# A change to a kernel

A Trainium2 kernel in raw Bass. Each change is traced through the code before it is run; then its result is given, and at the end why.

## The inputs

From the reference program:

~~~python
D_MODEL = 2048
BATCH = 1
SEQ = 256
DEPTH = 1
HEAD_DIM = 128
N_SB_HEADS = 8
N_DSA_HEADS = 8
N_IDX_HEADS = 16
IDX_DIM = 64
ROPE_THETA = 500000.0
ROPE_DIM = HEAD_DIM // 4
IDX_ROPE_DIM = IDX_DIM // 4
MAX_TOPK = 256
D_FF = 5632
CONV_WIDTH = 3
Q_BLOCK = 128
EPS = 1e-6
SB_W = N_SB_HEADS * HEAD_DIM
DSA_W = N_DSA_HEADS * HEAD_DIM
IDX_QW = N_IDX_HEADS * IDX_DIM
IN_SPLITS = (SB_W, SB_W, SB_W, DSA_W, DSA_W, DSA_W, IDX_QW, IDX_DIM, N_IDX_HEADS, D_MODEL, D_MODEL)
IN_COLS = sum(IN_SPLITS)
IN_OFFSETS = tuple(int(v) for v in np.cumsum(IN_SPLITS)[:-1])
kernel_name = "hybrid_stickbreak_dsa_convffn"
_drawn_inputs = setup_inputs
def setup_inputs(seed: int = 0) -> dict:
    key = jax.random.key(seed)
    ks = jax.random.split(key, 13)
    f32 = jnp.float32
    x = jax.random.normal(ks[0], (BATCH, SEQ, D_MODEL), f32)
    positions = jnp.broadcast_to(jnp.arange(SEQ, dtype=jnp.int32), (BATCH, SEQ))
    attn_norm_g = 1.0 + 0.02 * jax.random.normal(ks[1], (D_MODEL,), f32)
    w_in = jax.random.normal(ks[2], (D_MODEL, IN_COLS), f32) * D_MODEL ** -0.5
    q_norm_g = 1.0 + 0.02 * jax.random.normal(ks[3], (HEAD_DIM,), f32)
    k_norm_g = 1.0 + 0.02 * jax.random.normal(ks[4], (HEAD_DIM,), f32)
    w_branch = jax.random.normal(ks[5], (SB_W + DSA_W, D_MODEL), f32) * SB_W ** -0.5
    w_out = jax.random.normal(ks[6], (D_MODEL, D_MODEL), f32) * D_MODEL ** -0.5
    ffn_norm_g = 1.0 + 0.02 * jax.random.normal(ks[7], (D_MODEL,), f32)
    w_up = jax.random.normal(ks[8], (D_MODEL, 2 * D_FF), f32) * D_MODEL ** -0.5
    conv_w = jax.random.normal(ks[9], (CONV_WIDTH, 2 * D_FF), f32) * CONV_WIDTH ** -0.5
    conv_b = 0.01 * jax.random.normal(ks[10], (2 * D_FF,), f32)
    w_down = jax.random.normal(ks[11], (D_FF, D_MODEL), f32) * D_FF ** -0.5
    return {"x": x, "positions": positions, "attn_norm_g": attn_norm_g, "w_in": w_in,
            "q_norm_g": q_norm_g, "k_norm_g": k_norm_g, "w_branch": w_branch, "w_out": w_out,
            "ffn_norm_g": ffn_norm_g, "w_up": w_up, "conv_w": conv_w, "conv_b": conv_b,
            "w_down": w_down}
def setup_inputs(seed=0):
    import zlib
    import numpy as np
    out = dict(_drawn_inputs(seed))
    spreads = {}
    factors = {'attn_norm_g': 3.152, 'q_norm_g': 8.0, 'k_norm_g': 8.0, 'ffn_norm_g': 3.947, 'conv_b': 8.0}
    for name, (base, spread) in spreads.items():
        noise = np.random.default_rng([zlib.crc32(name.encode()), seed]).standard_normal(out[name].shape)
        drawn = base * np.exp(spread * noise) if base else spread * noise
        out[name] = __import__('jax').numpy.asarray(drawn.astype(out[name].dtype))
    for name, factor in factors.items():
        out[name] = (out[name] * factor).astype(out[name].dtype)
    return out
~~~

## The kernel

This version passes the check below. Parts that the changes do not touch are left out, as marked.

~~~python
import math
import numpy as np
import concourse.bass as bass
from concourse import mybir
from contextlib import ExitStack
def hybrid_layer(nc, x, positions, attn_norm_g, w_in, q_norm_g, k_norm_g, w_branch, w_out,
                 ffn_norm_g, w_up, conv_w, conv_b, w_down, out):
    f32 = mybir.dt.float32
    f32r = mybir.dt.float32r
    i32 = mybir.dt.int32
    ACT = mybir.ActivationFunctionType
    ALU = mybir.AluOpType
    AX = mybir.AxisListType
    ds = bass.ds
    P = 128
    S, D = x.shape[1], x.shape[2]
    TH = S // P
    KT = D // P
    HD = 128
    NH = 8
    NI, ID = 16, 64
    FF = w_down.shape[0]
    FT = FF // P
# ... lines 24 to 27 left out
    HALF = HD // 4 // 2
    IHALF = ID // 4 // 2
    GRP = 512
    CK = 2
    CPG = KT // CK
    BLOCK = 2 * GRP
    SLOTS = 4
    AHEAD = 3
    NB = 5
    TAIL_AT = 7 * BLOCK
    TAIL = ID + NI
    TAIL_CK = 4
    GATE_AT = TAIL_AT + TAIL
    KEYS = P + S
    C_ROWS = KT // TAIL_CK
# ... lines 43 to 52 left out
    ROUND = 1.5 * 2.0 ** 23
    TWO_PI_A, TWO_PI_B = 6.28125, 0.00193500518798828125
    TWO_PI_C = 2 * math.pi - TWO_PI_A - TWO_PI_B
    SIN_MAX = 3.1415925
    FREQS = [float(np.float32(500000.0) ** np.float32(-i / HALF)) for i in range(HALF)]
    ctx = ExitStack()
    with ctx:
        KB = 1024
# ... lines 61 to 63 left out
        def at(name, shape, offset, dtype=f32):
            assert offset + 4 * int(np.prod(shape)) <= ARENA
            return nc.alloc_sbuf_tensor_at(name, [P, *shape], dtype, offset=base + offset)
        def sem(name):
            return ctx.enter_context(nc.semaphore(name))
        hT = at("hT", [KT, 2 * S], 0, f32r)
# ... lines 70 to 76 stand in the diff
        qkT = at("qkT", [2 * NH, 2 * S], 104 * KB)
        oT = at("oT", [2 * NH, 2 * S], 104 * KB, f32r)
        h2T = at("h2T", [KT, 2 * S], 104 * KB, f32r)
        raw = [at(f"raw{i}", [2 * GRP], (136 + 4 * i) * KB) for i in range(SLOTS)]
        hi = [at(f"hi{i}", [2 * GRP], (152 + 4 * i) * KB, f32r) for i in range(SLOTS)]
        lo = [at(f"lo{i}", [2 * GRP], (168 + 4 * i) * KB, f32r) for i in range(SLOTS)]
        ident = at("ident", [P], 184 * KB)
        params = at("params", [2 * KT + 4 * 2 * FT], 184 * KB + 512)
# ... lines 85 to 88 left out
        tail = at("tail", [TH, TAIL], A0 + 2048)
# ... lines 90 to 105 left out
        rms_row = at("rms_row", [S], A0 + 17 * KB)
        one = at("one", [P], A0 + 18 * KB)
        Z0 = A0 + 19 * KB
        ss = at("ss", [TH, 4], Z0)
# ... lines 110 to 112 left out
        rstd2 = at("rstd2", [TH], Z0 + 96)
# ... lines 114 to 126 left out
        rows_in = at("rows_in", [6, P], 118 * KB)
        freq = at("freq", [HALF], 121 * KB)
        ang = at("ang", [2, TH, HALF], 121 * KB + 256)
        turn = at("turn", [2, TH, HALF], 121 * KB + 512)
        trig = at("trig", [2, TH, HALF], 121 * KB + 768)
        pos_i = at("pos_i", [TH], 122 * KB, i32)
        pos_f = at("pos_f", [TH], 122 * KB + 64)
        k_ix = at("k_ix", [TH, 2, ID], 123 * KB)
        rot_k = at("rot_k", [2, TH, 2, 2 * IHALF], 124 * KB)
        junk = at("junk", [TH, D], 32 * KB)
# ... lines 137 to 157 left out
        banks = [ctx.enter_context(nc.psum_tensor(f"bank{i}", [P, 512], f32)) for i in range(8)]
        A, B = banks[:4], banks[4:]
# ... lines 160 to 163 left out
        x_in = [sem(f"x_in{i}") for i in range(2 * TH)]
        pos_in = sem("pos_in")
        small_in = sem("small_in")
        conv_in = sem("conv_in")
# ... lines 168 to 170 left out
        const_sel = sem("const_sel")
        scale_set = sem("scale_set")
        rows_zero = sem("rows_zero")
        freq_set = sem("freq_set")
        warm_set = sem("warm_set")
        trig_step = sem("trig_step")
        angle_done = sem("angle_done")
        sin_done = sem("sin_done")
        cos_set = sem("cos_set")
        ss_done = sem("ss_done")
# ... lines 181 to 188 stand in the diff
        xT_hi = sem("xT_hi")
        xT_lo = sem("xT_lo")
# ... lines 191 to 194 left out
        tok_done = sem("tok_done")
# ... lines 196 to 225 left out
        qn_done = sem("qn_done")
        qn_T = sem("qn_T")
# ... lines 228 to 233 stand in the diff
        bcol_done = sem("bcol_done")
        staged_qk = sem("staged_qk")
# ... lines 236 to 268 left out
        diag_done = sem("diag_done")
        rms_full = sem("rms_full")
        rms_done = sem("rms_done")
# ... lines 272 to 296 left out
        def wait_full(engine, full, group, count, bank, end):
            if bank < count - 1:
                engine.wait_ge(full, (count - 1) * group + bank + 1)
# ... lines 300 to 302 left out
        def _(sp):
            def load(slot, dst, src):
                sp.dma_start(dst, src).then_inc(w_landed[slot], 16)
            def load_group(c0, w, step, col, n=CPG, width=GRP, per=CK):
                for j in range(n):
                    wait_alone(sp, lo_done, c0 + j - AHEAD + step)
# ... lines 309 to 323 stand in the diff
                               2 * BLOCK + (NB - 1) * BLOCK + g * GRP - BLOCK * b)
            with sp.Fori(0, 4) as g:
                load_group(C_HEADS, w_in, CPG * g, GRP * g)
            with sp.Fori(0, 8) as g:
                load_group(C_GATES, w_in, CPG * g, GATE_AT + GRP * g)
# ... lines 329 to 337 left out
            for m in range(2):
                for t in range(TH):
                    for h in range(2):
                        cols = slice(m * BLOCK + h * GRP, m * BLOCK + (h + 1) * GRP)
# ... lines 342 to 346 left out
        def _(act):
            def split(c0, step=0, slots=1, width=2 * GRP):
                s = c0 % SLOTS
                act.wait_ge(w_landed[s], 16 * (c0 // SLOTS + 1) + 16 * slots * step)
                if c0 >= SLOTS:
                    act.wait_ge(w_used, c0 - SLOTS + 1 + SLOTS * slots * step)
                act.activation(hi[s][:, 0:width], raw[s][:, 0:width], ACT.Copy)\
                    .then_inc(hi_done, 1)
# ... lines 355 to 405 stand in the diff
                        split(C_ROWS + AHEAD + g * CPG + j, b, 2 * CPG // SLOTS)
# ... lines 407 to 415 stand in the diff
                                for h in range(2):
                                    rows = slice(h * ID, (h + 1) * ID)
                                    act.activation(ikT[rows, h, :], B[0][rows, 0:S], ACT.Copy)\
                                        .then_inc(ikT_hi, 1)
                            continue
                        if g == 0 and j == 5:
                            act.wait_ge(iqT_full, 1 + b)
                            act.activation(iqT[:, :, :].rearrange("p a s -> p (a s)"),
                                           B[0][:, :], ACT.Copy).then_inc(iqT_hi, 1)
# ... lines 425 to 434 left out
                                           ACT.Relu).then_inc(relu_done, 1)
                    for t in range(TH):
# ... lines 437 to 444 stand in the diff
            def column_halves(full, done, bank, dst, group, end, tiles=range(4)):
                for ct in tiles:
                    wait_full(act, full, group, 4, ct, end)
                    act.activation(dst[ct][:, :], bank[ct][:, S:2 * S], ACT.Copy).then_inc(done, 1)
            def heads_body(qk, half):
                i = 2 * qk + half
                for j in range(CPG):
                    split(C_HEADS + AHEAD + j, i, CPG // SLOTS)
                    if j == 1:
                        act.activation(sq[:, :, :, :].rearrange("p r h d -> p r (h d)"),
                                       tok[:, 1:3, :, ds(2 * HD * i, 2 * HD)]
                                       .rearrange("p b t c -> p (b t) c"),
                                       ACT.Square).then_inc(sq_done, 1)
# ... lines 458 to 470 left out
            def gates_body(h):
                for j in range(CPG):
# ... lines 473 to 482 left out
                    if j == 2:
                        act.wait_ge(ntop_done, h + 1)
                        for t, (k0, k1) in enumerate(((0, P), (P, KEYS))):
                            act.activation(prob[:, k0:k1], logit[:, k0:k1], ACT.Exp,
                                           bias=ntop[:, t:t + 1], scale=SCALE,
                                           accum_out=psum_e[:, t:t + 1]).then_inc(prob_raw, 1)
# ... lines 489 to 504 left out
            def merged_hi(n, ct):
                act.wait_ge(mix_done, 4 * n + ct + 1)
                act.activation(mT[:, ds(4 * n + ct, 1), 0:S], br[0][ct][:, :].unsqueeze(1),
                               ACT.Copy).then_inc(mT_hi, 1)
            def branch_body(n, before):
                for j in range(CPG):
# ... lines 511 to 517 left out
                    if j in (5, 6):
                        for ct in (2 * j - 10, 2 * j - 9):
                            act.activation(sig[0][ct][:, :].unsqueeze(1),
                                           gates[:, ds(4 * n + ct, 1), :],
                                           ACT.Sigmoid).then_inc(sig_done, 1)
                    if j in (6, 7):
                        for ct in (2 * j - 12, 2 * j - 11):
                            act.activation(sig[1][ct][:, :].unsqueeze(1),
# ... lines 526 to 531 stand in the diff
            def out_body(m, first):
                for g in range(2):
                    for j in range(CPG):
                        split(C_OUT + AHEAD + g * CPG + j, m, 2 * CPG // SLOTS)
# ... lines 536 to 541 left out
                    for t in range(TH):
                        act.wait_ge(row_done, 4 * m + 2 * g + t + 1)
                        act.wait_ge(ss_done, 2 * TH + 4 * m + 2 * g + t - 1)
                        act.activation(junk2[:, t, :],
                                       y[:, t, ds(GRP * 2 * m + GRP * g, GRP)], ACT.Square,
                                       accum_out=ss[:, t, ds(2 * m + g, 1)]).then_inc(ss_done, 1)
# ... lines 548 to 580 left out
            def up_body(n, before):
                for j in range(2 * CPG):
                    split(C_UP + AHEAD + j, n, 2 * CPG // SLOTS)
                    if before:
                        up_step(n, j)
                    elif j == 1:
                        norm_rstd(1)
# ... lines 588 to 595 stand in the diff
            with act.Fori(1, NU) as n:
                up_body(n, True)
            LAST = 3 * SLOTS
            for j in range(LAST):
                split(C_DOWN + AHEAD + j)
# ... lines 601 to 608 left out
        def _(dve):
            def split(c0, step=0, slots=1, width=2 * GRP):
                s = c0 % SLOTS
                dve.wait_ge(hi_done, c0 + 1 + SLOTS * slots * step)
# ... lines 613 to 621 stand in the diff
                    .then_inc(var_done, 1)
                dve.wait_ge(var_done, 2 * k + 1)
                dve.tensor_scalar(var2[:, :], var2[:, :], 1.0 / D, EPS, ALU.mult, ALU.add)\
# ... lines 625 to 630 stand in the diff
                    dve.scalar_tensor_tensor(
                        dst[:, kt, S:2 * S], B[kt % 4][:, 0:S],
                        params[:, gain + kt:gain + kt + 1], dst[:, kt, 0:S].bitcast(f32),
                        ALU.mult, ALU.subtract).then_inc(xT_lo, 1)
            prime(dve, score_add, taken_done, sb_done, ds_done)
            steps = [0]
            def then(instruction):
# ... lines 638 to 674 stand in the diff
            dve.tensor_tensor(tailT[0:TAIL, :], A[2][0:TAIL, 0:S], tailT[0:TAIL, :], ALU.add)\
                .then_inc(tailT_done, 1)
            def tables():
                dve.wait_ge(sin_done, 1)
# ... lines 679 to 685 left out
                for e in range(2):
                    cols = slice(e * IHALF, (e + 1) * IHALF)
                    dve.tensor_copy(cos_i[:, :, cols], trig[:, 1, :, 0:HALF:2])\
                        .then_inc(cos_set, 1)
                    dve.tensor_scalar(sin_i[:, :, cols], trig[:, 0, :, 0:HALF:2],
                                      (-1.0, 1.0)[e], None, ALU.mult).then_inc(cos_set, 1)
            halves = ((0, 0, P), (1, P, KEYS))
            def rows_body(b, index):
                for g in range(2):
# ... lines 695 to 700 stand in the diff
                            dve.tensor_scalar(wix[:, :, :], tail[:, :, ID:TAIL], IDX_SCALE, None,
                                              ALU.mult).then_inc(wix_done, 1)
                        if not index and (g, j) == (1, 4):
                            dve.wait_ge(ikT_hi, 2)
                            for h in range(2):
                                rows = slice(h * ID, (h + 1) * ID)
# ... lines 707 to 715 left out
                        if index and g == 1 and j in (2, 6):
                            pair = j // 4
                            for h in range(2):
                                for t, k0, k1 in halves:
# ... lines 720 to 722 left out
                                    dve.scalar_tensor_tensor(
                                        scores[:, k0:k1], relu[pair][:, h, k0:k1],
                                        wix[:, t, ds(4 * (b - 1) + k, 1)], scores[:, k0:k1],
                                        ALU.mult, ALU.add).then_inc(score_add, 1)
# ... lines 727 to 731 left out
            def column_sums(ready, done, bank, halves_, count, dst, tiles=range(4)):
                for ct in tiles:
# ... lines 734 to 739 stand in the diff
                    n = 2 * ROUNDS * i + 2 * r + t
                    wait_alone(dve, taken_done, 1 + n)
# ... lines 742 to 745 left out
            def heads_body(qk, half):
                i = 2 * qk + half
                for j in range(CPG):
                    split(C_HEADS + AHEAD + j, i, CPG // SLOTS)
                    if j == 2:
                        dve.wait_ge(sq_done, i + 1)
                        dve.tensor_reduce(ms[:, :], sq[:, :, :, :].rearrange(
                            "p r h d -> p (r h) d"), AX.X, ALU.add).then_inc(ms_done, 1)
# ... lines 754 to 758 left out
                    if j == 4:
                        dve.wait_ge(hrstd_done, i + 1)
                        for r in range(4):
                            dve.tensor_tensor(
                                qn[:, r, :, :],
                                tok[:, 1 + r // 2, r % 2, ds(2 * HD * i, 2 * HD)]
                                .rearrange("p (h d) -> p h d", h=2),
                                rstd[:, 2 * r:2 * r + 2].unsqueeze(2).to_broadcast([P, 2, HD]),
                                ALU.mult).then_inc(qn_scaled, 1)
                    if j in (3, 5):
# ... lines 769 to 774 stand in the diff
                    heads_body(qk, half)
            dve.wait_ge(taken_done, 1 + 2 * TOPK // 8)
            dve.tensor_scalar(bias[:, :], scores[:, :], (NONCAUSAL + TAKEN) / 2, MASKED,
                              ALU.is_gt, ALU.mult).then_inc(bias_raw, 1)
            def gates_body(h):
                for j in range(CPG):
# ... lines 781 to 793 left out
                    if j == 2:
                        dve.wait_ge(ln_done, h + 1)
                        dve.scalar_tensor_tensor(stay[:, :], B[0][:, 0:KEYS], 0.0, soft[:, :],
                                                 ALU.max, ALU.add).then_inc(stay_raw, 1)
                    if j == 3:
                        dve.wait_ge(prob_raw, 2 * h + 2)
# ... lines 800 to 805 stand in the diff
                    dve.tensor_tensor(oT[:, ds(at_head, 1), S:2 * S], bank[:, 0:S].unsqueeze(1),
                                      oT[:, ds(at_head, 1), 0:S].bitcast(f32), ALU.subtract)\
# ... lines 808 to 886 left out
            def up_body(n, before):
                for j in range(2 * CPG):
                    split(C_UP + AHEAD + j, n, 2 * CPG // SLOTS)
                    if before:
                        up_step(n, j)
# ... lines 892 to 901 stand in the diff
                        gate_step(n, j - CPG)
            up_body(0, False)
# ... lines 904 to 909 left out
            def add_rows(m):
                for t in range(TH):
                    for g in range(2):
                        cols = y[:, t, m * BLOCK + g * GRP:m * BLOCK + (g + 1) * GRP]
                        wait_full(dve, down_full, m, 4, 2 * t + g, C_DOWN + FT * (m + 1))
# ... lines 915 to 930 left out
        def _(pool):
# ... lines 932 to 994 left out
            def gains_body(i):
                pool.wait_ge(qn_scaled, 4 * i + 4)
                for r in range(4):
                    pool.tensor_tensor(
                        qn[:, r, :, :], qn[:, r, :, :],
                        qk_gain[:, r // 2:r // 2 + 1, :].to_broadcast([P, 2, HD]),
                        ALU.mult).then_inc(qn_gain, 1)
# ... lines 1002 to 1004 left out
            pool.wait_ge(scale_set, 2)
            def stage_sb(h):
                pool.tensor_tensor(sb_k[:, :].unsqueeze(1), qkT[:, ds(h, 1), S:2 * S],
                                   sb_scale[:, :].unsqueeze(1).to_broadcast([P, 1, S]),
                                   ALU.mult).then_inc(staged_qk, 1)
                pool.tensor_copy(sb_q[:, :].unsqueeze(1), qkT[:, ds(h, 1), 0:S])\
                    .then_inc(staged_qk, 1)
            def stage_ds(h):
                pool.tensor_copy(ds_qk[:, :].unsqueeze(1), qkT[:, ds(NH + h, 1), :])\
# ... lines 1014 to 1020 stand in the diff
            gains_body(3)
# ... lines 1022 to 1025 left out
            def head_body(h, more):
                pool.wait_ge(ds_full, 1 + h)
                pool.tensor_copy(sb_v[:, :, :], tok[:, 0, :, ds(HD * h, HD)]).then_inc(staged_v, 1)
                pool.tensor_copy(ds_v[:, :, :], tok[:, 3, :, ds(HD * h, HD)]).then_inc(staged_v, 1)
# ... lines 1030 to 1034 left out
                for t, (k0, k1) in enumerate(((0, P), (P, KEYS))):
                    pool.tensor_scalar(prob[:, k0:k1], prob[:, k0:k1], pinv[:, t:t + 1], None,
                                       ALU.mult).then_inc(prob_done, 1)
# ... lines 1038 to 1041 left out
                pool.affine_select(out=diagonal(stick), in_=diagonal(stick), compare_op=ALU.is_gt,
                                   fill=0.0, base=0, pattern=[[0, 2], [1, P]],
# ... lines 1044 to 1050 stand in the diff
            head_body(NH - 1, False)
            def mix_body(n, last):
                for ct in range(4):
                    pool.wait_ge(sig_done, 8 * n + ct + 1)
                    pool.wait_ge(col_done, 48 + 4 * n + ct + 1)
                    pool.tensor_tensor(br[0][ct][:, :], br[0][ct][:, :], sig[0][ct][:, :],
                                       ALU.mult).then_inc(mix_a, 1)
# ... lines 1058 to 1061 left out
                for ct in range(4):
                    pool.wait_ge(sig_done, 8 * n + 4 + ct + 1)
                    pool.wait_ge(bcol_done, 4 * n + ct + 1)
                    pool.tensor_tensor(br[1][ct][:, :], br[1][ct][:, :], sig[1][ct][:, :],
                                       ALU.mult).then_inc(mix_b, 1)
# ... lines 1067 to 1076 left out
            def begin(b, n, ct, ready, at_, done):
# ... lines 1078 to 1081 left out
                pool.tensor_tensor(u[b][ct][:, 2:S + 2], u[b][ct][:, 2:S + 2], rms_row[:, :],
                                   ALU.mult).then_inc((gate_scaled, val_scaled)[b], 1)
# ... lines 1084 to 1090 left out
            def val_tiles(n):
                for ct in range(4):
# ... lines 1093 to 1096 left out
                    pool.tensor_tensor(c, c, column(CONV_B + FT, e), ALU.add)\
                        .then_inc(val_bias, 1)
# ... lines 1099 to 1105 stand in the diff
            with pool.Fori(2, NU) as n:
                val_tiles(n - 1)
# ... lines 1108 to 1110 left out
        def _(pe):
            def mm(o, l, r, start, stop):
                return pe.matmul(o, l, r, start=start, stop=stop, skip_group_check=True)
# ... lines 1114 to 1149 left out
            def transposes(k, kts, src):
                for kt in kts:
                    if kt >= 4:
                        pe.wait_ge(xT_lo, k * KT + kt - 3)
                    for t in range(TH):
# ... lines 1155 to 1182 stand in the diff
                pe.wait_ge(lo_done, c + 1)
                for j in range(TAIL_CK):
                    kt = TAIL_CK * c + j
# ... lines 1186 to 1196 stand in the diff
                                   [(A[2 * g + t], t, 0, GRP) for t in range(TH)], j == 0,
                                   j == CPG - 1, free, tok_full)
                        if not index:
                            if (g, j) == (0, 2):
                                pe.wait_ge(tailT_done, 1)
                                for t in range(TH):
                                    i = pe.transpose(B[1][:, t * TAIL:(t + 1) * TAIL],
# ... lines 1204 to 1209 stand in the diff
                                for t in range(TH):
                                    i = pe.transpose(
                                        B[0][:, t * P:(t + 1) * P],
                                        k_ix[:, t, :, :].rearrange("p e d -> p (e d)"),
                                        ident[:, :])
# ... lines 1215 to 1340 left out
            def up_body(n):
                first_pair = isinstance(n, int)
                def free_a(ct):
                    if first_pair:
                        pe.wait_ge(row_done, 6 + max(0, ct - 1))
                    else:
# ... lines 1347 to 1353 stand in the diff
                    for j in range(CPG):
                        if first_pair and b == 0:
                            pe.wait_ge(xT_lo, KT + CK * (j + 1))
                        cols_chunk(C_UP + b * CPG + 2 * CPG * n + j + 1, j % SLOTS, h2T,
                                   range(CK * j, CK * (j + 1)), (A, B)[b], j == 0,
                                   j == CPG - 1, (free_a, free_b)[b],
                                   (col_full, bcol_full)[b])
                        if first_pair and b == 0 and 1 <= j < 5:
# ... lines 1362 to 1373 stand in the diff
            for m in range(2):
                def free_down(o):
                    if m == 0:
                        pe.wait_ge(col_done, 64 + 4 * NU)
# ... lines 1378 to 1403 left out
~~~

## The check

Each version is built for the chip and then run in the instruction-level simulator with its race detector on. The run must end, and the outputs must be finite and agree with the reference within bounds. A version can fail by a data race, a semaphore race, a deadlock, NaN or inf, wrong values, a read of memory that it has not written, or a refusal by the build. The simulator fills memory that was never written with NaN and refuses most reads of bytes that still belong to an earlier tile.

## Change 1, to the kernel above

~~~diff
--- before.py
+++ after.py
@@ -70,7 +70,6 @@
         mT = at("mT", [KT, 2 * S], 0, f32r)
         tok = at("tok", [NB, TH, BLOCK], 32 * KB)
         gates = at("gates", [2 * KT, S], 72 * KB)
-        xn = at("xn", [TH, D], 72 * KB)
         diag = at("diag", [TH, P], 72 * KB)
         y = at("y", [TH, D], 88 * KB)
         ffT = at("ffT", [FT, 2 * S], 0, f32r)
@@ -181,8 +180,6 @@
         var_done = sem("var_done")
         inv_done = sem("inv_done")
         rstd_done = sem("rstd_done")
-        xn0_done = sem("xn0_done")
-        xn1_done = sem("xn1_done")
         params_T = sem("params_T")
         params_done = sem("params_done")
         xT_full = sem("xT_full")
@@ -228,6 +225,7 @@
         qkT_done = sem("qkT_done")
         col_full = sem("col_full")
         part_done = sem("part_done")
+        col_scaled = sem("col_scaled")
         col_done = sem("col_done")
         bcol_full = sem("bcol_full")
         bpart_done = sem("bpart_done")
@@ -309,15 +307,15 @@
                     rows = w[j * per * P:(j + 1) * per * P, ds(col, width)]
                     load(j % SLOTS, raw[j % SLOTS][:, :].rearrange("p (k c) -> p k c", k=per),
                          rows.rearrange("(k p) c -> p k c", p=P))
-            for t in range(TH):
-                for half in range(2):
-                    cols = slice(half * BLOCK, (half + 1) * BLOCK)
+            for half in range(2):
+                cols = slice(half * BLOCK, (half + 1) * BLOCK)
+                for t in range(TH):
                     sp.dma_start(y[:, t, cols], x[0, t * P:(t + 1) * P, cols])\
-                        .then_inc(x_in[2 * t + half], 16)
-            for c in range(C_ROWS):
-                rows = w_in[c * TAIL_CK * P:(c + 1) * TAIL_CK * P, TAIL_AT:TAIL_AT + TAIL]
-                load(c, raw[c][:, 0:TAIL_CK * TAIL].rearrange("p (k c) -> p k c", k=TAIL_CK),
-                     rows.rearrange("(k p) c -> p k c", p=P))
+                        .then_inc(x_in[2 * half + t], 16)
+                for c in range(C_ROWS // 2 * half, C_ROWS // 2 * (half + 1)):
+                    rows = w_in[c * TAIL_CK * P:(c + 1) * TAIL_CK * P, TAIL_AT:TAIL_AT + TAIL]
+                    load(c, raw[c][:, 0:TAIL_CK * TAIL].rearrange("p (k c) -> p k c", k=TAIL_CK),
+                         rows.rearrange("(k p) c -> p k c", p=P))
             with sp.Fori(0, NB) as b:
                 for g in range(2):
                     load_group(C_ROWS + g * CPG, w_in, 2 * CPG * b,
@@ -355,51 +353,51 @@
             def norm_rstd(k):
                 act.wait_ge(inv_done, k + 1)
                 act.activation(rstd2[:, :], inv2[:, :], ACT.Sqrt).then_inc(rstd_done, 1)
+            def rms_copy(k):
+                act.wait_ge(rms_full, k + 1)
+                act.activation(rms_row[:, :], B[0][:, 0:S], ACT.Copy).then_inc(rms_done, 1)
             def transposed_hi(dst, gain, k, kts):
                 for kt in kts:
                     act.wait_ge(xT_full, k * KT + kt + 1)
                     act.activation(dst[:, kt, 0:S], B[kt % 4][:, 0:S], ACT.Copy,
                                    scale=params[:, gain + kt:gain + kt + 1]).then_inc(xT_hi, 1)
             prime(act, relu_done)
-            for t in range(TH):
-                act.dma_start(pos_i[:, t:t + 1], positions[0, t * P:(t + 1) * P].unsqueeze(1))\
-                    .then_inc(pos_in, 16)
             act.wait_ge(rows_zero, 1)
             act.dma_start(rows_in[0:KT, 0, :], attn_norm_g.rearrange("(t p) -> t p", p=P))\
                 .then_inc(small_in, 16)
             act.dma_start(rows_in[0:KT, 1, :], ffn_norm_g.rearrange("(t p) -> t p", p=P))\
                 .then_inc(small_in, 16)
+            for t in range(TH):
+                act.dma_start(pos_i[:, t:t + 1], positions[0, t * P:(t + 1) * P].unsqueeze(1))\
+                    .then_inc(pos_in, 16)
             act.wait_ge(warm_set, 1)
             act.activation(warm[:, :], warm[:, :], ACT.Sqrt).then_inc(passed, 1)
-            for t in range(TH):
-                for half in range(2):
-                    act.wait_ge(x_in[2 * t + half], 16)
-                    act.activation(junk[:, t, half * BLOCK:(half + 1) * BLOCK],
-                                   y[:, t, half * BLOCK:(half + 1) * BLOCK], ACT.Square,
-                                   accum_out=ss[:, t, half:half + 1]).then_inc(ss_done, 1)
+            def squares(half, t):
+                act.wait_ge(x_in[2 * half + t], 16)
+                act.activation(junk[:, t, half * BLOCK:(half + 1) * BLOCK],
+                               y[:, t, half * BLOCK:(half + 1) * BLOCK], ACT.Square,
+                               accum_out=ss[:, t, half:half + 1]).then_inc(ss_done, 1)
             act.wait_ge(params_T, 1)
-            act.activation(params[:, :], B[3][:, 0:2 * KT + 8 * FT], ACT.Copy)\
+            act.activation(params[:, 0:2 * KT], A[3][:, 0:2 * KT], ACT.Copy)\
                 .then_inc(params_done, 1)
-            split(0, width=TAIL_CK * TAIL)
+            act.wait_ge(params_done, 1)
+            for c in range(C_ROWS):
+                transposed_hi(hT, 0, 0, range(TAIL_CK * c, TAIL_CK * (c + 1)))
+                split(c, width=TAIL_CK * TAIL)
+            squares(0, 0)
+            split(C_ROWS)
+            squares(0, 1)
+            squares(1, 0)
+            split(C_ROWS + 1)
+            squares(1, 1)
+            act.wait_ge(params_T, 2)
+            act.activation(params[:, 2 * KT:2 * KT + 8 * FT], A[3][:, 2 * KT:2 * KT + 8 * FT],
+                           ACT.Copy).then_inc(params_done, 1)
+            split(C_ROWS + 2)
             norm_rstd(0)
-            def norm_piece(p):
-                act.activation(xn[:, 1, p * GRP:(p + 1) * GRP], y[:, 1, p * GRP:(p + 1) * GRP],
-                               ACT.Copy, scale=rstd2[:, 1:2]).then_inc(xn1_done, 1)
-            act.wait_ge(rstd_done, 1)
-            act.wait_ge(params_done, 1)
-            norm_piece(0)
-            for c in range(C_ROWS):
-                if c + 1 < C_ROWS:
-                    norm_piece(c + 1)
-                    split(c + 1, width=TAIL_CK * TAIL)
-                transposed_hi(hT, 0, 0, range(TAIL_CK * c, TAIL_CK * (c + 1)))
-            for c in range(C_ROWS, C_ROWS + AHEAD):
-                split(c)
             act.wait_ge(w_used, C_ROWS)
             act.activation(tailT[0:TAIL, :], A[2][0:TAIL, S:2 * S], ACT.Copy)\
                 .then_inc(tailT_half, 1)
-            act.wait_ge(angle_done, 1)
-            act.activation(trig[:, :, :, :], ang[:, :, :, :], ACT.Sin).then_inc(sin_done, 1)
             def rows_body(b, index):
                 for g in range(2):
                     for j in range(CPG):
@@ -407,9 +405,16 @@
                         if not index:
                             if (g, j) == (0, 3):
                                 act.wait_ge(tail_full, 1)
-                                act.activation(tail[:, :, :], B[1][:, 0:TH * TAIL]
-                                               .rearrange("p (t c) -> p t c", t=TH),
-                                               ACT.Copy).then_inc(tok_done, TH)
+                                for t in range(TH):
+                                    act.activation(tail[:, t, :],
+                                                   B[1][:, t * TAIL:(t + 1) * TAIL], ACT.Copy,
+                                                   scale=rstd2[:, t:t + 1]).then_inc(tok_done, 1)
+                            if (g, j) == (0, 5):
+                                rms_copy(0)
+                            if (g, j) == (0, 6):
+                                act.wait_ge(angle_done, 1)
+                                act.activation(trig[:, :, :, :], ang[:, :, :, :], ACT.Sin)\
+                                    .then_inc(sin_done, 1)
                             if (g, j) == (1, 4):
                                 act.wait_ge(kixT_full, 1)
                                 act.wait_ge(ikT_zero, 2)
@@ -437,8 +442,8 @@
                         wait_full(act, tok_full, 2 * b + g, TH, t,
                                   C_ROWS + CPG * (g + 1) + 2 * CPG * b)
                         act.activation(tok[:, ds(NB - 1 - b, 1), t, g * GRP:(g + 1) * GRP],
-                                       A[2 * g + t][:, :].unsqueeze(1), ACT.Copy)\
-                            .then_inc(tok_done, 1)
+                                       A[2 * g + t][:, :].unsqueeze(1), ACT.Copy,
+                                       scale=rstd2[:, t:t + 1]).then_inc(tok_done, 1)
             rows_body(0, False)
             with act.Fori(1, NB) as b:
                 rows_body(b, True)
@@ -526,6 +531,7 @@
                                            gates[:, ds(KT + 4 * n + ct, 1), :],
                                            ACT.Sigmoid).then_inc(sig_done, 1)
                 column_halves(bcol_full, bpart_done, B, partb, n, C_BRANCH + CPG + CPG * n)
+            act.wait_ge(col_scaled, 12)
             branch_body(0, False)
             with act.Fori(1, 4) as n:
                 branch_body(n, True)
@@ -588,8 +594,7 @@
                     elif 3 <= j < 7:
                         transposed_hi(h2T, KT, 1, [KT - 4 + j - 3])
                     elif j == 7:
-                        act.wait_ge(rms_full, 1)
-                        act.activation(rms_row[:, :], B[0][:, 0:S], ACT.Copy).then_inc(rms_done, 1)
+                        rms_copy(1)
                     if j >= CPG:
                         gate_step(n, j - CPG)
             up_body(0, False)
@@ -613,9 +618,6 @@
                 dve.tensor_tensor(lo[s][:, 0:width], raw[s][:, 0:width],
                                   hi[s][:, 0:width].bitcast(f32), ALU.subtract)\
                     .then_inc(lo_done, 1)
-            def norm_piece(p):
-                dve.tensor_scalar(xn[:, 0, p * GRP:(p + 1) * GRP], y[:, 0, p * GRP:(p + 1) * GRP],
-                                  rstd2[:, 0:1], None, ALU.mult).then_inc(xn0_done, 1)
             def mean_squares(k, parts):
                 dve.wait_ge(ss_done, 2 * TH + 4 * TH * k)
                 dve.tensor_reduce(var2[:, :], ss[:, :, 0:parts], AX.X, ALU.add)\
@@ -625,6 +627,11 @@
                     .then_inc(var_done, 1)
                 dve.wait_ge(var_done, 2 * k + 2)
                 dve.reciprocal(inv2[:, :], var2[:, :]).then_inc(inv_done, 1)
+            def rms_diagonal(k):
+                dve.wait_ge(rstd_done, k + 1)
+                for t in range(TH):
+                    dve.tensor_scalar(diag[:, t, :], ident[:, :], rstd2[:, t:t + 1], None,
+                                      ALU.mult).then_inc(diag_done, 1)
             def transposed_lo(dst, gain, k, kts):
                 for kt in kts:
                     dve.wait_ge(xT_hi, k * KT + kt + 1)
@@ -638,37 +645,31 @@
                 steps[0] += 1
                 instruction.then_inc(trig_step, 1)
                 dve.wait_ge(trig_step, steps[0])
-            dve.wait_ge(pos_in, 16 * TH)
-            dve.wait_ge(freq_set, HALF)
-            then(dve.tensor_copy(pos_f[:, :], pos_i[:, :]))
-            for q in range(2):
-                for t in range(TH):
-                    then(dve.tensor_scalar(ang[:, q, t, :], freq[:, :], pos_f[:, t:t + 1], None,
-                                           ALU.mult))
-            for q in range(2):
-                then(dve.tensor_scalar(turn[:, q, :, :], ang[:, q, :, :], 1.0 / (2 * math.pi),
-                                       0.25 * q, ALU.mult, ALU.add))
-            then(dve.tensor_scalar(turn[:, :, :, :], turn[:, :, :, :], ROUND, None, ALU.add))
-            then(dve.tensor_scalar(turn[:, :, :, :], turn[:, :, :, :], -ROUND, None, ALU.add))
-            def flat(t):
-                return t[:, :, :, :].rearrange("p a b c -> p (a b c)")
-            for piece in (TWO_PI_A, TWO_PI_B, TWO_PI_C):
-                then(dve.scalar_tensor_tensor(flat(ang), flat(turn), -piece, flat(ang),
-                                              ALU.mult, ALU.add))
-            then(dve.tensor_scalar(ang[:, 1, :, :], ang[:, 1, :, :], math.pi / 2, None, ALU.add))
-            dve.tensor_scalar(flat(ang), flat(ang), SIN_MAX, -SIN_MAX, ALU.min, ALU.max)\
-                .then_inc(angle_done, 1)
-            dve.wait_ge(const_sel, 2)
-            mean_squares(0, 2)
-            split(0, width=TAIL_CK * TAIL)
-            dve.wait_ge(rstd_done, 1)
-            norm_piece(0)
+            def angles():
+                dve.wait_ge(pos_in, 16 * TH)
+                dve.wait_ge(freq_set, HALF)
+                then(dve.tensor_copy(pos_f[:, :], pos_i[:, :]))
+                for q in range(2):
+                    for t in range(TH):
+                        then(dve.tensor_scalar(ang[:, q, t, :], freq[:, :], pos_f[:, t:t + 1], None,
+                                               ALU.mult))
+                for q in range(2):
+                    then(dve.tensor_scalar(turn[:, q, :, :], ang[:, q, :, :], 1.0 / (2 * math.pi),
+                                           0.25 * q, ALU.mult, ALU.add))
+                then(dve.tensor_scalar(turn[:, :, :, :], turn[:, :, :, :], ROUND, None, ALU.add))
+                then(dve.tensor_scalar(turn[:, :, :, :], turn[:, :, :, :], -ROUND, None, ALU.add))
+                def flat(t):
+                    return t[:, :, :, :].rearrange("p a b c -> p (a b c)")
+                for piece in (TWO_PI_A, TWO_PI_B, TWO_PI_C):
+                    then(dve.scalar_tensor_tensor(flat(ang), flat(turn), -piece, flat(ang),
+                                                  ALU.mult, ALU.add))
+                then(dve.tensor_scalar(ang[:, 1, :, :], ang[:, 1, :, :], math.pi / 2, None, ALU.add))
+                dve.tensor_scalar(flat(ang), flat(ang), SIN_MAX, -SIN_MAX, ALU.min, ALU.max)\
+                    .then_inc(angle_done, 1)
             dve.wait_ge(params_done, 1)
             for c in range(C_ROWS):
-                if c + 1 < C_ROWS:
-                    norm_piece(c + 1)
-                    split(c + 1, width=TAIL_CK * TAIL)
                 transposed_lo(hT, 0, 0, range(TAIL_CK * c, TAIL_CK * (c + 1)))
+                split(c, width=TAIL_CK * TAIL)
             for c in range(C_ROWS, C_ROWS + AHEAD):
                 split(c)
             dve.wait_ge(tailT_half, 1)
@@ -695,6 +696,13 @@
                     for j in range(CPG):
                         split(C_ROWS + AHEAD + g * CPG + j, b, 2 * CPG // SLOTS)
                         if not index and (g, j) == (0, 0):
+                            dve.wait_ge(const_sel, 2)
+                            mean_squares(0, 2)
+                        if not index and (g, j) == (0, 2):
+                            rms_diagonal(0)
+                        if not index and (g, j) == (0, 3):
+                            angles()
+                        if not index and (g, j) == (0, 6):
                             tables()
                         if not index and (g, j) == (0, 4):
                             dve.wait_ge(tok_done, TH)
@@ -734,6 +742,10 @@
                     dve.wait_ge(ready, count + ct + 1)
                     dve.tensor_tensor(dst(ct), bank[ct][:, 0:S].unsqueeze(1),
                                       halves_[ct][:, :].unsqueeze(1), ALU.add).then_inc(done, 1)
+            def scale_columns(tiles, count):
+                dve.wait_ge(col_done, count)
+                dve.tensor_tensor(tiles, tiles, rms_row[:, :].unsqueeze(1)
+                                  .to_broadcast([P, 4, S]), ALU.mult).then_inc(col_scaled, 1)
             ROUNDS = TOPK // 8 // 4
             def take(i, r):
                 for t, k0, k1 in halves:
@@ -769,6 +781,8 @@
                         take(i, j // 4)
                 column_sums(part_done, col_done, A, part, 4 * i,
                             lambda ct: qkT[:, ds(4 * half + ct, 1), ds(S * qk, S)])
+                scale_columns(qkT[:, ds(4 * half, 4), ds(S * qk, S)], 4 * i + 4)
+            dve.wait_ge(rms_done, 1)
             dve.wait_ge(score_masked, 1)
             with dve.Fori(0, 2) as qk:
                 with dve.Fori(0, 2) as half:
@@ -800,6 +814,7 @@
                         dve.reciprocal(pinv[:, :], psum_e[:, :]).then_inc(pinv_done, 1)
                 column_sums(part_done, col_done, A, part, 16 + 4 * h,
                             lambda ct: gates[:, ds(4 * h + ct, 1), :])
+                scale_columns(gates[:, ds(4 * h, 4), :], 16 + 4 * h + 4)
                 for ready, done, bank, at_head in ((sb_hi, sb_done, B[2], h),
                                                    (ds_hi, ds_done, B[3], NH + h)):
                     dve.wait_ge(ready, h + 1)
@@ -892,10 +907,7 @@
                     elif j == 0:
                         mean_squares(1, 4)
                     elif j == 2:
-                        dve.wait_ge(rstd_done, 2)
-                        for t in range(TH):
-                            dve.tensor_scalar(diag[:, t, :], ident[:, :], rstd2[:, t:t + 1], None,
-                                              ALU.mult).then_inc(diag_done, 1)
+                        rms_diagonal(1)
                     elif 3 <= j < 7:
                         transposed_lo(h2T, KT, 1, [KT - 4 + j - 3])
                     if j >= CPG:
@@ -1014,7 +1026,7 @@
                     .then_inc(staged_qk, 1)
             with pool.Fori(0, 3) as i:
                 gains_body(i)
-            pool.wait_ge(col_done, 12)
+            pool.wait_ge(col_scaled, 3)
             pool.wait_ge(qkT_done, 2)
             stage_sb(0)
             stage_ds(0)
@@ -1044,7 +1056,7 @@
                                    channel_multiplier=-1).then_inc(stick_done, 1)
                 if more:
                     stage_ds(h + 1)
-            pool.wait_ge(col_done, 16)
+            pool.wait_ge(col_scaled, 4)
             pool.wait_ge(qkT_done, 8)
             with pool.Fori(0, NH - 1) as h:
                 head_body(h, True)
@@ -1099,7 +1111,7 @@
                     pool.wait_ge(val_bias, e + 1)
                     pool.wait_ge(silu_done, e + 1)
                     pool.tensor_tensor(c, c, silu[ct][:, :], ALU.mult).then_inc(act_done, 1)
-            pool.wait_ge(rms_done, 1)
+            pool.wait_ge(rms_done, 2)
             gate_tiles(0)
             val_tiles(0)
             gate_tiles(1)
@@ -1155,28 +1167,33 @@
                         i = pe.transpose(B[kt % 4][:, t * P:(t + 1) * P],
                                          src[:, t, kt * P:(kt + 1) * P], ident[:, :])
                     i.then_inc(xT_full, 1)
+            def spread_rms(k):
+                pe.wait_ge(diag_done, TH * (k + 1))
+                pe.wait_ge(xT_lo, KT * (k + 1) - 3)
+                for t in range(TH):
+                    i = mm(B[0][:, t * P:(t + 1) * P], one[:, :], diag[:, t, :], True, True)
+                i.then_inc(rms_full, 1)
             prime(pe, iqT_full, sb_full, ds_full)
             def keep_warm(count):
                 for _ in range(count):
                     pe.transpose(A[0][:, 0:P], ident[:, :], ident[:, :])
             pe.wait_ge(const_sel, 2)
-            keep_warm(40)
+            keep_warm(8)
             pe.wait_ge(small_in, 16 * 2)
-            pe.wait_ge(conv_in, 16 * 2)
-            for r, (n, at_) in enumerate(((KT, 0), (KT, KT), *((2 * FT, 2 * KT + 2 * FT * k)
-                                                               for k in range(4)))):
-                i = pe.transpose(B[3][:, at_:at_ + n], rows_in[0:n, r, :], ident[0:n, 0:n])
+            for r in range(2):
+                i = pe.transpose(A[3][:, KT * r:KT * (r + 1)], rows_in[0:KT, r, :],
+                                 ident[0:KT, 0:KT])
             i.then_inc(params_T, 1)
-            keep_warm(16)
-            pe.wait_ge(params_done, 1)
-            pe.wait_ge(xn0_done, 1)
-            pe.wait_ge(xn1_done, 1)
-            transposes(0, range(TAIL_CK), xn)
+            keep_warm(8)
+            for t in range(TH):
+                pe.wait_ge(x_in[t], 16)
+            transposes(0, range(TAIL_CK), y)
             for c in range(C_ROWS):
+                if c == 1:
+                    for t in range(TH):
+                        pe.wait_ge(x_in[2 + t], 16)
                 if c + 1 < C_ROWS:
-                    pe.wait_ge(xn0_done, c + 2)
-                    pe.wait_ge(xn1_done, c + 2)
-                    transposes(0, range(TAIL_CK * (c + 1), TAIL_CK * (c + 2)), xn)
+                    transposes(0, range(TAIL_CK * (c + 1), TAIL_CK * (c + 2)), y)
                 pe.wait_ge(xT_lo, TAIL_CK * (c + 1))
                 wh = hi[c][:, 0:TAIL_CK * TAIL].rearrange("p (k c) -> p k c", k=TAIL_CK)
                 wl = lo[c][:, 0:TAIL_CK * TAIL].rearrange("p (k c) -> p k c", k=TAIL_CK)
@@ -1186,11 +1203,20 @@
                     mm(A[2][0:TAIL, :], wh[:, j, :], hT[:, kt, :], kt == 0, False)
                     i = mm(A[2][0:TAIL, 0:S], wl[:, j, :], hT[:, kt, 0:S], False, kt == KT - 1)
                 i.then_inc(w_used, 1)
+            pe.wait_ge(conv_in, 16 * 2)
+            pe.wait_ge(params_done, 1)
+            for k in range(4):
+                at_ = 2 * KT + 2 * FT * k
+                i = pe.transpose(A[3][:, at_:at_ + 2 * FT], rows_in[0:2 * FT, 2 + k, :],
+                                 ident[0:2 * FT, 0:2 * FT])
+            i.then_inc(params_T, 1)
             def rows_body(b, index):
                 for g in range(2):
                     def free(t):
                         if index:
                             pe.wait_ge(tok_done, 2 + 4 * (b - 1) + 2 * g + t + 1)
+                        elif g == 1:
+                            pe.wait_ge(params_done, 2)
                     for j in range(CPG):
                         rows_chunk(C_ROWS + g * CPG + j + 1 + 2 * CPG * b, j % SLOTS, hT,
                                    range(CK * j, CK * (j + 1)), GRP,
@@ -1204,6 +1230,8 @@
                                                      tailT[0:TAIL, t * P:(t + 1) * P],
                                                      ident[0:TAIL, 0:TAIL])
                                 i.then_inc(tail_full, 1)
+                            if (g, j) == (0, 4):
+                                spread_rms(0)
                             if (g, j) == (1, 3):
                                 pe.wait_ge(kix_a, 2)
                                 pe.wait_ge(kix_done, 1)
@@ -1347,7 +1375,7 @@
                         pe.wait_ge(col_done, 64 + 4 * n - 4 + ct + 1)
                 def free_b(ct):
                     if first_pair:
-                        pe.wait_ge(rms_done, 1)
+                        pe.wait_ge(rms_done, 2)
                     else:
                         pe.wait_ge(bcol_done, 16 + 4 * n - 4 + ct + 1)
                 for b in range(2):
@@ -1362,12 +1390,7 @@
                             pe.wait_ge(row_done, 4 * TH)
                             transposes(1, [KT - 4 + j - 1], y)
                         if first_pair and b == 0 and j == 5:
-                            pe.wait_ge(diag_done, TH)
-                            pe.wait_ge(xT_lo, 2 * KT - 3)
-                            for t in range(TH):
-                                i = mm(B[0][:, t * P:(t + 1) * P], one[:, :], diag[:, t, :],
-                                       True, True)
-                            i.then_inc(rms_full, 1)
+                            spread_rms(1)
             up_body(0)
             with pe.Fori(1, NU) as n:
                 up_body(n)
~~~

### Trace

1. The hunks, in order.
- Allocation: `xn` (72 KB) goes; `diag` stays at 72 KB.
- Semaphores: `xn0_done` and `xn1_done` go; `col_scaled` is new.
- SP: x loads go half by half, with `x_in[2 * half + t]`; tail weight chunks 0,1 and then 2,3 are interleaved.
- ACT prologue: `rms_copy`, `squares`, a split `params` copy from `A[3]`, a new order of `transposed_hi`/`split`, `norm_rstd(0)` after `split(C_ROWS + 2)`, and Sin moved.
- ACT rows: `tail` and `tok` scaled by `rstd2`; `rms_copy(0)` at (0,5), Sin at (0,6).
- ACT branch and FFN: `col_scaled` 12; `rms_copy(1)`.
- DVE prologue: `norm_piece` goes, `rms_diagonal` is new, `angles()` is wrapped, and the early `mean_squares(0, 2)` goes.
- DVE rows: `mean_squares` at (0,0), `rms_diagonal(0)` at (0,2), `angles` at (0,3), `tables` at (0,6).
- DVE heads and gates: `scale_columns`, and `rms_done` 1.
- Pool: waits on `col_scaled` 3 and 4, and `rms_done` 2.
- PE: `spread_rms`, params transposes in two parts into `A[3]`, transposes straight from `y`, `params_done` 2 in `free`, `rms_done` 2 in `free_b`.

2. SP and x. D = 2048, so KT = 16, and C_ROWS = 16 // 4 = 4. `half` 0 gives `x_in[0]`, `x_in[1]`; `half` 1 gives `x_in[2]`, `x_in[3]`. PE waits on `x_in[t]` before kt 0..3 (columns 0..511) and still reads only half 0 for kt 4..7 (up to column 1023). At c = 1 it waits on `x_in[2 + t]` before kt 8..11, which start at column 1024. Each byte of `y` is awaited. ACT's `squares(half, t)` uses the same index.

3. `params` in two parts. Columns 0..31 of `A[3]` are written before `params_T` 1, and columns 32..383 before `params_T` 2; 384 fp32 fit a 512-column bank. PE waits on `params_done` 1 before the second write, so it cannot meet ACT's first read. In rows g = 1, `A[3]` is reused only after `pe.wait_ge(params_done, 2)`. `A[2]` is reused after PE has passed `tailT_done` at (0,2). No collision appears.

4. Transposes and tail, first trip. PE writes `B[0..3]` for kt 0..3; ACT writes the high parts, then DVE the low parts; PE at kt = 4 waits on `xT_lo` 1. ACT's `split(0)` gives `hi_done` 1, and DVE's `split(0)` gives `lo_done` 1. PE's c = 0 waits on `xT_lo` 4 and `lo_done` 1, then raises `w_used` to 1. The last trip, c = 3, needs `xT_lo` 16 and `lo_done` 4 and gives `w_used` 4. ACT's `split(4)`, `split(5)` and `split(6)` need `w_used` 1, 2 and 3, all reachable. This part runs.

5. ACT after that. `squares` supplies four `ss_done` increments on top of whatever base the passing code has. `act.wait_ge(params_T, 2)` needs PE past the tail and `conv_in`, which step 4 allows. Then come `split(C_ROWS + 2)`, which makes `hi_done` 7, and `norm_rstd(0)`. The latter is `act.wait_ge(inv_done, k + 1)`, that is `inv_done` >= 1. Who raises it, and when?

6. The only printed increment is `dve.reciprocal(inv2[:, :], var2[:, :]).then_inc(inv_done, 1)` inside `mean_squares`. The early DVE call `mean_squares(0, 2)` is deleted; the new call stands in DVE's `rows_body` under `if not index and (g, j) == (0, 0)`. The other call, `mean_squares(1, 4)`, is in the FFN. The `prime` calls printed for ACT, DVE and PE do not name `inv_done`.

7. Can DVE reach (0,0)? Its program before `rows_body` is `wait_ge(params_done, 1)`, four rounds of `transposed_lo` and `split(c)`, `split(4)`..`split(6)`, and then `dve.wait_ge(tailT_half, 1)`. The splits need `hi_done` 7, which ACT has given. `tailT_half` is raised by ACT's `act.activation(tailT[0:TAIL, :], A[2][0:TAIL, S:2 * S], ACT.Copy).then_inc(tailT_half, 1)`, which stands after `norm_rstd(0)` in ACT's program.
   ACT therefore waits on `inv_done` 1 from DVE, while DVE waits on `tailT_half` 1 from ACT. Each increment stands behind the other engine's wait. The Trainium skill gives ScalarE and VectorE strict FIFO queues, so neither later instruction can pass the blocked one.

8. Is there a second edge of the same kind? DVE's `rows_body` begins each j with `split(C_ROWS + AHEAD + g * CPG + j, ...)`. At (0,0) that is chunk 7, which waits on `hi_done` 8 before `mean_squares`. ACT's `split(7)` is in its own `rows_body`, also after `norm_rstd(0)`. So even without the `tailT_half` wait, the cycle would close through `hi_done`: 7 is reached, 8 is needed.

9. Could an omitted line break it? The ACT stretch from `split(C_ROWS + 2)` to the `tailT` copy and the DVE stretch from the loop of splits to `dve.wait_ge(tailT_half, 1)` are printed whole. An increment of `inv_done` by another engine that is not ordered behind the reciprocal could have let the passing version's `norm_rstd(0)` read `inv2` before the reciprocal. Nothing printed suggests one.

10. The remaining engines. PE finishes the tail and the params transposes, then runs row chunks 4..6, whose splits exist; at (0,2) it stops on `tailT_done`, which DVE raises only after its blocked wait. SP stops at a later `lo_done`. Pool's `col_scaled` waits are not met. All of them follow the ACT–DVE cycle.

11. Later places. `scale_columns` on `qkT` counts 4 increments over the heads trips (i = 0..3) and 8 over the gates, which agrees with the waits 3, 4 and 12. `rms_copy(0)` reads `B[0]` after `spread_rms(0)`, which waits on `xT_lo` 13, so the kt = 12 readers are done. The second `spread_rms` waits on `diag_done` 4 and `xT_lo` 29, which agree. The row reads of `rstd2` at (0,3) come behind `tail_full`, which descends from `tailT_half`, issued on ACT after the Sqrt. Whether hidden buffers share `rms_row`'s bytes in the heads phase is left out and does not decide anything.

12. Weighing. No race or bad value is found ahead of the stop. The cycle `inv_done` 1 -> `tailT_half` 1 -> `inv_done` 1 is met on every schedule, before the first rows trip on ACT or DVE. The forecast is a deadlock: ACT stays in `norm_rstd(0)` and DVE stays at `tailT_half`.

Verdict before the run: it deadlocks (chance of passing: 2 in 100).

### Result

The version deadlocked.

~~~text
DeadlockException: Deadlock detected!
simulate(): machine quiescent with 44 timeline(s) still parked — deadlock:
  core 0 I-1318: parked on SemWait { wait: SyncWait { sync_type: semaphore, id: 128, ant_name: Some("inv_done"), wait_mode: sem_ge_imm, wait_value: Some(1), wait_reg: None }, receive_overhead_ns: 8 }
  core 0 I-262: parked on SemWait { wait: SyncWait { sync_type: semaphore, id: 105, ant_name: Some("lo_done"), wait_mode: sem_ge_reg, wait_value: None, wait_reg: Some("SP_tmp_259") }, receive_overhead_ns: 0 }
  core 0 I-2651: parked on SemWait { wait: SyncWait { sync_type: semaphore, id: 135, ant_name: Some("tailT_half"), wait_mode: sem_ge_imm, wait_value: Some(1), wait_reg: None }, receive_overhead_ns: 7 }
  core 0 I-4087: parked on SemWait { wait: SyncWait { sync_type: semaphore, id: 139, ant_name: Some("tok_done"), wait_mode: sem_ge_imm, wait_value: Some(2), wait_reg: None }, receive_overhead_ns: 8 }
  core 0 I-4840: parked on SemWait { wait: SyncWait { sync_type: semaphore, id: 136, ant_name: Some("tailT_done"), wait_mode: sem_ge_imm, wait_value: Some(1), wait_reg: None }, receive_overhead_ns: 29 }
[cut]
~~~

## Trying a fix

Steps 5 to 7 found it: I-1318 is ACT's `norm_rstd(0)` at `inv_done` 1, and I-2651 is DVE at `tailT_half` 1. The Sqrt has to follow chunk 7's split and the `tailT` copy, yet precede the first use of `rstd2` at (0, 3).

~~~diff
--- before.py
+++ after.py
@@ -395,5 +395,4 @@
                            ACT.Copy).then_inc(params_done, 1)
             split(C_ROWS + 2)
-            norm_rstd(0)
             act.wait_ge(w_used, C_ROWS)
             act.activation(tailT[0:TAIL, :], A[2][0:TAIL, S:2 * S], ACT.Copy)\
@@ -404,5 +403,8 @@
                         split(C_ROWS + AHEAD + g * CPG + j, b, 2 * CPG // SLOTS)
                         if not index:
+                            if (g, j) == (0, 1):
+                                norm_rstd(0)
                             if (g, j) == (0, 3):
+                                act.wait_ge(rstd_done, 1)
                                 act.wait_ge(tail_full, 1)
                                 for t in range(TH):
~~~

ACT now raises `tailT_half` and `hi_done` 8 before it waits on `inv_done` 1, so DVE reaches `mean_squares`. The Sqrt at (0, 1) feeds DVE's diagonal at (0, 2), and the added `rstd_done` wait orders ACT's scale reads at (0, 3). No count changes. The main risk is a fault that the deadlock hid, likely a left-out buffer sharing `rms_row` or `one`, or a left-out reader of unscaled columns. Chance of passing: 77 in 100.

The patched version failed with a data race.

~~~text
RaceCondition: Single-core race (core 0)
READ(one_99) without proper synchronization with prior op WRITE(one_99) which is Pool instruction #33, but this READ is only synchronized with Pool instructions through #12.
Prior Instruction I-4082 :  PL Memset out=[dt.float32@one_99_set:[[128, 128], [1, 128]]] mode=Const constant=1065353216  update:S[scale_set]++1
Current Instruction I-4871 :  PE Matmult wait:S[xT_lo]>=13 out=[dt.float32@bank4_set:[[512, 128], [1, 128]]] in=[dt.float32@diag_53_set:[[256, 128], [1, 128]], dt.float32@one_99_set:[[128, 128], [1, 128]]] start_tensor_calc=True stop_tensor_calc=True tile_size=(128, 128) tile_position=(0, 0) 
~~~

### A second try, on top of the first

The first cause was right: `norm_rstd(0)` no longer deadlocks, and PE now reaches `spread_rms(0)` at (0, 4), where a race that the deadlock hid shows. I-4871 is the matmul that reads `one` behind `xT_lo` 13 (16 * 1 - 3). I-4082, Pool's instruction #33, writes `one` and raises `scale_set`; PE is ordered only after Pool's #12. Neither `diag_done` nor `xT_lo` descends from that memset. Before the change `one` was read only in the FFN, behind later Pool work; the new early call set the race off. PE has to wait until the memset has ended. The only printed use of `scale_set` is Pool's own wait for 2, so 2 is likely its whole count, `sb_scale` and `one`. The wait goes into `spread_rms`, which holds both reads of `one`.

~~~diff
--- before.py
+++ after.py
@@ -1171,4 +1171,5 @@
                     i.then_inc(xT_full, 1)
             def spread_rms(k):
+                pe.wait_ge(scale_set, 2)
                 pe.wait_ge(diag_done, TH * (k + 1))
                 pe.wait_ge(xT_lo, KT * (k + 1) - 3)
~~~

With `scale_set` at 2, PE is ordered after the memset of `one`, which needs nothing from PE at that point, so no new cycle is expected. The chief doubt is the count: the memsets are left out, and if `one` were a third increment, 2 would not cover it. A further fault may still be hidden, likely a left-out buffer on the bytes of `rms_row` during the heads, or a left-out reader of unscaled columns. Chance of passing: 76 in 100.

The patched version passed the check.

The run confirms that ACT and DVE no longer block each other and that `pe.wait_ge(scale_set, 2)` orders the memset of `one` ahead of PE's read; no chip ran the patched version. The patch cures both faults. The value 2 was a guess at left-out memsets: the pass shows that it is reached and covers `one`, not that it is the whole count. No run tested `act.wait_ge(rstd_done, 1)` alone. The first try called the use of `rstd2` at (0, 3) the first one; that is ACT's first, while DVE's `rms_diagonal(0)` reads it at (0, 2), behind its own `rstd_done` wait. Calling `mean_squares(0, 2)` before DVE's `tailT_half` wait is another place, which no run tested together with this change.

## Why change 1 failed

The deciding rule is program order in the code, with the Trainium skill's strict FIFO for ScalarE and VectorE. In the kernel before the change the early `mean_squares(0, 2)` stood ahead of DVE's `tailT_half` wait.

A chip would hang too, on the same semaphores; this is not run.

The second fault has its own rule: a first reader moved earlier on another engine needs a wait that descends from the write of each operand, constants included.

The trace in hindsight. The forecast was right. Step 7 decided it, with step 6 finding the printed increment of `inv_done`. Step 8's recount holds, as does step 10's account of PE and SP.

Step 9 infers from the absence of another printed increment of `inv_done`; the park on value 1 settles that none came. Step 11 closed the `rstd2` reads through "issued on ACT after the Sqrt"; the patched version, which moves the Sqrt behind the `tailT` copy, has an explicit `rstd_done` wait. Step 11 also followed `spread_rms(0)` through `xT_lo` but did not ask what orders the write of `one`, and the first try's run stopped there. Its `rms_row` doubt rests on left-out lines; the patched version met no failure from it.

To carry over. When a producer is moved later on one in-order engine, list every wait now ahead of it, and check that none depends on an increment that the consumer's engine issues only after waiting for that producer. When a reader is moved earlier, check that a wait orders the write of each of its operands, constants too.
